# Two-layer differential attention and bidirectional gated recurrence transformer with gated feed-forward

A Trainium2 kernel in Tile, and a series of changes to it. Each change is traced through the code, then its result is given.

Activations stay on chip as xT, with the gain-scaled input held as the float32r pair hh and hl; weights are streamed through raw, split into hi and lo, and multiplied by three matmuls per chunk in mm3. Each of the two layers runs four recurrence heads in hgrn_head, differential attention over four heads, a gated merge and a feed-forward block. PSUM is two pools of four banks: pmain for projections and pside for scores, transposes and norms. In hgrn_head the score matrix A is assembled from levels 64 down to 2 plus two "nr" products, each narrower level overwriting diagonal blocks of the wider one, with the factor tiles sharing four slots of tag fac. Data dependencies and slot releases are tracked automatically, while behind and issue_after add ordering edges by hand.

## The inputs

The reference program's inputs, by name, type and shape:

~~~text
x: float32 [1, 512, 1024]
positions: int32 [1, 512]
w_in: float32 [2, 1024, 6144]
da_lambda: float32 [2, 4, 64]
da_norm: float32 [2, 512]
hg_lb_logits: float32 [2, 2, 512]
hg_norm: float32 [2, 512]
w_a: float32 [2, 512, 1024]
w_b: float32 [2, 512, 1024]
w_o: float32 [2, 1024, 1024]
attn_norm: float32 [2, 1024]
ffn_norm: float32 [2, 1024]
w_gate: float32 [2, 1024, 2816]
w_up: float32 [2, 1024, 2816]
w_down: float32 [2, 2816, 1024]
final_norm: float32 [1024]
~~~

## The kernel

This version passes the check below.

~~~python
import math
from contextlib import ExitStack
import concourse.bass as bass
import concourse.tile as tile
from concourse import mybir
from concourse.masks import make_identity
from concourse._compat import with_exitstack
F32 = mybir.dt.float32
F32R = mybir.dt.float32r
I32 = mybir.dt.int32
I8 = mybir.dt.int8
AF = mybir.ActivationFunctionType
ALU = mybir.AluOpType
AX = mybir.AxisListType
PSUM = bass.MemoryType.PSUM
P = 128
D = 1024
DC = D // P
T = 512
TC = T // P
LAYERS = 2
HEADS = 4
FFN = 2816
FC = FFN // P
EPS = 1e-6
THETA = 500000.0
ROT = 16
FAC = 4
A_Q, A_K, A_V, B_Q, B_FF, B_FB, B_I, B_G, G_A, G_B = (
    0, 512, 1024, 1536, 2048, 2560, 3072, 3584, 4096, 5120)
V_ATT, V_FFN, V_DA, V_HG, V_LB = 0, 16, 32, 40, 48
def _bits(x, n):
    m, e = math.frexp(x)
    return math.ldexp(math.floor(m * (1 << n)), e - n)
@with_exitstack
def kernel_body(
    ctx: ExitStack,
    tc: tile.TileContext,
    x: bass.AP,
    small: bass.AP,
    positions: bass.AP,
    w_in: bass.AP,
    da_lambda: bass.AP,
    w_a: bass.AP,
    w_b: bass.AP,
    w_o: bass.AP,
    w_gate: bass.AP,
    w_up: bass.AP,
    w_down: bass.AP,
    final_norm: bass.AP,
    out: bass.AP,
):
    nc = tc.nc
    PE, DVE, ACT, POOL = nc.tensor, nc.vector, nc.scalar, nc.gpsimd
    load = nc.sync.dma_start
    urgent = tc.high_priority
    def act(o, i, func, bias=None, scale=None, accum=None):
        kw = {}
        if bias is not None:
            kw["bias"] = bias
        if scale is not None:
            kw["scale"] = scale
        if accum is not None:
            kw["accum_out"] = accum
        return ACT.activation(o, i, func, **kw)
    def tt(o, a, b, op):
        return DVE.tensor_tensor(o, a, b, op)
    def stt(o, a, s, b, op0, op1):
        return DVE.scalar_tensor_tensor(o, a, s, b, op0, op1)
    def tsc(o, a, s1, s2, op0, op1=None):
        if op1 is None:
            return DVE.tensor_scalar(o, a, s1, None, op0)
        return DVE.tensor_scalar(o, a, s1, s2, op0, op1)
    def split_act(src, hi, lo):
        return ACT.copy(hi, src), tt(lo, src, hi.bitcast(F32), ALU.subtract)
    def behind(ins, other):
        tc.add_manual_dep(ins.ins, other.ins.name,
                          mybir.DependencyInfo(mybir.DependencyClass.NoSync, mybir.DependencyReason.DATA),
                          reason="keep the tensor engine from waiting")
    cp = ctx.enter_context(tc.tile_pool(name="const", bufs=1))
    wp = ctx.enter_context(tc.tile_pool(name="wraw", bufs=2))
    hp = ctx.enter_context(tc.tile_pool(name="wsplit", bufs=3))
    pm = ctx.enter_context(tc.tile_pool(name="pmain", bufs=4, space=PSUM))
    pside = ctx.enter_context(tc.tile_pool(name="pside", bufs=4, space=PSUM))
    sm = ctx.enter_context(tc.tile_pool(name="small", bufs=2))
    def bank(name="s"):
        return pside.tile([P, T], F32, tag="s", name=name)
    def mbank(name="m"):
        return pm.tile([P, T], F32, tag="m", name=name)
    ident = cp.tile([P, P], F32, name="ident")
    make_identity(nc, ident)
    ones = cp.tile([P, P], F32, name="ones")
    DVE.memset(ones, 1.0)
    ones_r = cp.tile([P, P], F32R, name="ones_r")
    DVE.tensor_copy(ones_r, ones)
    fixed = cp.tile([P, 2], F32, name="fixed")
    eps, one = fixed[:, 0:1], fixed[:, 1:2]
    DVE.memset(eps, EPS)
    DVE.memset(one, 1.0)
    seg = cp.tile([P, 8 * 65], F32, name="seg")
    DVE.memset(seg, 1.0)
    DVE.memset(seg.rearrange("p (b c) -> p b c", c=65)[:, :, 0:1], 0.0)
    masks = cp.tile([P, 5, P], I8, name="masks")
    vecs = cp.tile([P, 64], F32, name="vecs")
    cos = cp.tile([P, TC, 8], F32, name="cos")
    sin = cp.tile([P, TC, 8], F32, name="sin")
    dcoef = cp.tile([P, LAYERS, 2], F32, name="dcoef")
    lbt = cp.tile([P, 8], F32, name="lbt")
    ln1m = cp.tile([P, 8], F32, name="ln1m")
    dgain = cp.tile([P, 8], F32, name="dgain")
    rcol = cp.tile([P, TC], F32, name="rcol")
    rcol8 = cp.tile([P, TC], F32, name="rcol8")
    xT = cp.tile([P, DC, T], F32, name="xT")
    hh = cp.tile([P, DC, T], F32R, tag="hh", name="hh")
    hl = cp.tile([P, DC, T], F32R, tag="hl", name="hl")
    rbc = cp.tile([P, T], F32, name="rbc")
    sacc = cp.tile([P, T], F32, name="sacc")
    ready = {}
    def normed(src, c, gain):
        hi = act(hh[:, c, :], src, AF.Copy, scale=gain)
        return hi, stt(hl[:, c, :], src, gain, hh[:, c, :].bitcast(F32), ALU.mult, ALU.subtract)
    def squares(c, first):
        if first:
            act(sacc, xT[:, c, :], AF.Square)
        else:
            sq = sm.tile([P, T], F32, tag="sq", name="sq")
            act(sq, xT[:, c, :], AF.Square)
            tt(sacc, sacc, sq, ALU.add)
    def absorb(c, gain, first):
        normed(xT[:, c, :], c, gain)
        squares(c, first)
    def rsqrt_mean(o, ps, n):
        act(o, ps, AF.Ln, bias=eps, scale=1.0 / n)
        return act(o, o, AF.Exp, scale=-0.5)
    def row_scale(cols):
        sh = sm.tile([P, T], F32R, tag="sqh", name="sqh", bufs=1)
        sl = sm.tile([P, T], F32R, tag="sql", name="sql", bufs=1)
        _, mark = split_act(sacc, sh, sl)
        ps = bank("ssx")
        behind(PE.matmul(ps, ones_r, sh, start=True, stop=False), mark)
        PE.matmul(ps, ones_r, sl, start=False, stop=True)
        done = rsqrt_mean(rbc, ps, D)
        if cols:
            pt = bank("rt")
            for i in range(TC):
                PE.transpose(pt[:, i * P:(i + 1) * P], rbc[:, i * P:(i + 1) * P], ident)
            DVE.tensor_copy(rcol, pt.rearrange("p (i c) -> p i c", c=P)[:, :, 0])
            tsc(rcol8, rcol, 0.125, None, ALU.mult)
        return done
    def wload(src):
        _, k, c = src.shape
        raw = wp.tile([P, 2048], F32, tag="raw", name="raw")
        v = raw[:, :k * c].rearrange("p (k c) -> p k c", c=c)
        load(v, src)
        return v
    def wsplit(v):
        _, k, c = v.shape
        hi = hp.tile([P, 1024], F32R, tag="hi", name="hi")[:, :k * c].rearrange("p (k c) -> p k c", c=c)
        lo = hp.tile([P, 1024], F32R, tag="lo", name="lo")[:, :k * c].rearrange("p (k c) -> p k c", c=c)
        split_act(v, hi, lo)
        return hi, lo
    def rows(w, k0, nk, c0, n):
        return w[k0 * P:(k0 + nk) * P, c0:c0 + n].rearrange("(k p) c -> p k c", p=P)
    def mm3(ps, lh, ll, rh, rl, start, stop):
        PE.matmul(ps, lh, rh, start=start, stop=False)
        PE.matmul(ps, lh, rl, start=False, stop=False)
        PE.matmul(ps, ll, rh, start=False, stop=stop)
    def project_fm(w, cols, evac, k=DC, ah=None, al=None):
        ah = hh if ah is None else ah
        al = hl if al is None else al
        width = 2048 // k
        i = 0
        while i < len(cols):
            n = 1
            parts = ready.pop(cols[i], None)
            if parts is None:
                while n * P < width and i + n < len(cols) and cols[i + n] == cols[i] + n * P:
                    n += 1
                with urgent():
                    raw = wload(rows(w, 0, k, cols[i], n * P))
            for j in range(n):
                with urgent():
                    wh, wl = parts or wsplit(raw[:, :, j * P:(j + 1) * P])
                ps = mbank()
                for c in range(k):
                    mm3(ps, wh[:, c, :], wl[:, c, :], ah[:, c, :], al[:, c, :], c == 0, c == k - 1)
                with urgent():
                    evac(i + j, ps)
            i += n
    def project_tm(w, c0, evac):
        ps = [mbank() for _ in range(TC)]
        for g in range(2):
            with urgent():
                raw = wload(rows(w, 4 * g, 4, c0, 512))
            for s in range(2):
                with urgent():
                    wh, wl = wsplit(raw[:, 2 * s:2 * s + 2, :])
                for t in range(TC):
                    for j in range(2):
                        c = 4 * g + 2 * s + j
                        tok = slice(t * P, (t + 1) * P)
                        mm3(ps[t], hh[:, c, tok], hl[:, c, tok], wh[:, j, :], wl[:, j, :],
                            c == 0, c == DC - 1)
        for t in range(TC):
            with urgent():
                evac(t, ps[t])
    lnexp = ACT.preload_act_table_set("natural_log_exp_and_others")
    for j in range(5):
        b = 1 << j
        m = masks[:, j, :]
        POOL.memset(m, 1)
        POOL.affine_select(out=m, in_=m, pattern=[[-b, P // b], [0, b]], base=0, channel_multiplier=1,
                           compare_op=ALU.is_ge, fill=0)
        POOL.affine_select(out=m, in_=m, pattern=[[b, P // b], [0, b]], base=b - 1, channel_multiplier=-1,
                           compare_op=ALU.is_ge, fill=0)
    with tc.tile_pool(name="init", bufs=1, reuse_waits="tile") as ip:
        posi = ip.tile([P, TC], I32, name="posi")
        lam = ip.tile([P, 512], F32, name="lam")
        chunks = lambda c, n: load(xT[:, c:c + n, :], x[c * P:(c + n) * P, :].rearrange("(c p) t -> p c t", p=P))
        scale = lambda c, n: norms.extend(normed(xT[:, i, :], i, vecs[:, V_ATT + i:V_ATT + i + 1])
                                          for i in range(c, c + n))
        norms = []
        with urgent():
            ACT.dma_start(vecs, small)
            first = [wp.tile([P, 2048], F32, tag="raw", name="raw")[:, :DC * P].rearrange("p (k c) -> p k c", c=P)
                     for _ in range(2)]
            chunks(0, 1)
            load(first[0][:, 0:4, :], rows(w_in[0], 0, 4, B_FF, P))
            load(first[0][:, 4:8, :], rows(w_in[0], 4, 4, B_FF, P))
            chunks(1, 2)
            chunks(3, 2)
            load(first[1], rows(w_in[0], 0, DC, B_FF + P, P))
            chunks(5, 3)
            load(posi, positions.rearrange("o (c p) -> p (o c)", p=P))
        load(lam, da_lambda.rearrange("l a b -> (l a b)").unsqueeze(0).to_broadcast([P, 512]))
        with urgent():
            for i in range(2):
                ready[B_FF + i * P] = [hp.tile([P, 1024], F32R, tag=tag, name=tag).rearrange("p (k c) -> p k c", c=P)
                                       for tag in ("hi", "lo")]
            def split(i, k0, n):
                hi, lo = ready[B_FF + i * P]
                k = slice(k0, k0 + n)
                norms.append(split_act(first[i][:, k, :], hi[:, k, :], lo[:, k, :]))
            split(0, 0, 4)
            scale(0, 2)
            split(0, 4, 4)
            scale(2, 2)
            split(1, 0, 4)
            scale(4, 2)
            split(1, 4, 4)
            scale(6, 2)
            for a, b in zip(norms, norms[1:]):
                for j in range(2):
                    behind(b[j], a[j])
        with tc.issue_after(norms[-1][1].ins):
            for c in range(DC):
                squares(c, c == 0)
            lv = lam.rearrange("p (g j e) -> p g j e", j=2, e=64)
            lp = ip.tile([P, 4, 64], F32, name="lp")
            tt(lp, lv[:, :, 0, :], lv[:, :, 1, :], ALU.mult)
            ls = ip.tile([P, 4], F32, name="ls")
            DVE.tensor_reduce(ls, lp, AX.X, ALU.add)
            act(ls, ls, AF.Exp)
            for l in range(LAYERS):
                lam_init = 0.8 - 0.6 * math.exp(-0.3 * l)
                DVE.memset(dcoef[:, l, 0:1], 1.0)
                tt(dcoef[:, l, 1:2], ls[:, 2 * l + 1:2 * l + 2], ls[:, 2 * l:2 * l + 1], ALU.subtract)
                tsc(dcoef[:, l, 1:2], dcoef[:, l, 1:2], -lam_init, None, ALU.add)
                tsc(dgain[:, 4 * l:4 * l + 4], vecs[:, V_DA + 4 * l:V_DA + 4 * l + 4],
                    1.0 - lam_init, None, ALU.mult)
            lg = vecs[:, V_LB:V_LB + 16].rearrange("p (d l h) -> p d l h", d=2, l=2)
            sme = ip.tile([P, 2, 2, 4], F32, name="sme")
            smx = ip.tile([P, 2, 4], F32, name="smx")
            tt(smx, lg[:, :, 0, :], lg[:, :, 1, :], ALU.max)
            for l in range(2):
                tt(sme[:, :, l, :], lg[:, :, l, :], smx, ALU.subtract)
            sme_f = sme.rearrange("p d l h -> p (d l h)")
            act(sme_f, sme_f, AF.Exp)
            tt(smx, sme[:, :, 0, :], sme[:, :, 1, :], ALU.add)
            smx_f = smx.rearrange("p d h -> p (d h)")
            DVE.reciprocal(smx_f, smx_f)
            for l in range(2):
                tt(sme[:, :, l, :], sme[:, :, l, :], smx, ALU.mult)
            lbv = lbt.rearrange("p (d h) -> p d h", d=2)
            tt(lbv, sme[:, :, 0, :], sme[:, :, 1, :], ALU.add)
            tt(lbv, lbv, sme[:, :, 0, :], ALU.subtract)
            act(ln1m, lbt, AF.Ln, bias=one, scale=-1.0)
            scaled_in = row_scale(True)
            sins = []
            invf = ip.tile([P, 8], F32, name="invf")
            for i in range(8):
                DVE.memset(invf[:, i:i + 1], THETA ** (-2.0 * i / ROT))
            posf = ip.tile([P, TC], F32, name="posf")
            DVE.tensor_copy(posf, posi)
            ang = ip.tile([P, TC, 8], F32, name="ang")
            tt(ang, posf.unsqueeze(2).to_broadcast([P, TC, 8]),
               invf.unsqueeze(1).to_broadcast([P, TC, 8]), ALU.mult)
            ang = ang.rearrange("p a b -> p (a b)")
            magic = 1.5 * 2.0 ** 23
            tau = 2.0 * math.pi
            c1 = _bits(tau, 8)
            c2 = _bits(tau - c1, 8)
            c3 = _bits(tau - c1 - c2, 8)
            c4 = tau - c1 - c2 - c3
            lim = 3.1415925
            for dst, quarter in ((sin, 0.0), (cos, 0.25)):
                n = ip.tile([P, 32], F32, tag="n", name="n")
                nh = ip.tile([P, 32], F32, tag="nh", name="nh")
                r = ip.tile([P, 32], F32, tag="r", name="r")
                tsc(n, ang, 1.0 / tau, quarter, ALU.mult, ALU.add)
                tsc(n, n, magic, None, ALU.add)
                tsc(n, n, -magic, None, ALU.add)
                tsc(nh, n, 1.0 / 256, magic, ALU.mult, ALU.add)
                tsc(nh, nh, -magic, 256.0, ALU.add, ALU.mult)
                tt(n, n, nh, ALU.subtract)
                stt(r, nh, -c1, ang, ALU.mult, ALU.add)
                for part, c in ((n, c1), (nh, c2), (n, c2), (nh, c3), (n, c3), (nh, c4), (n, c4)):
                    stt(r, part, -c, r, ALU.mult, ALU.add)
                if quarter:
                    tsc(r, r, 0.5 * math.pi, None, ALU.add)
                tsc(r, r, lim, -lim, ALU.min, ALU.max)
                with tc.issue_after(scaled_in.ins):
                    sins.append(act(dst.rearrange("p a b -> p (a b)"), r, AF.Sin))
            with tc.issue_after(sins[-1].ins):
                lnexp = ACT.preload_act_table_set("natural_log_exp_and_others")
    def sigmoid(v):
        act(v, v, AF.Exp, scale=-1.0)
        act(v, v, AF.Ln, bias=one)
        return act(v, v, AF.Exp, scale=-1.0)
    def head_squares(ps):
        sq = sm.tile([P, T], F32, tag="sq", name="hsq")
        act(sq, ps, AF.Square)
        sh = sm.tile([P, T], F32R, tag="sqh", name="sqh", bufs=1)
        sl = sm.tile([P, T], F32R, tag="sql", name="sql", bufs=1)
        first = ACT.copy(sh, sq)
        tt(sl, sq, sh.bitcast(F32), ALU.subtract)
        return (ps, sq, sh, sl), first
    def head_norm(ps, sq, sh, sl, gain, mark):
        ss = bank("hss")
        mm = PE.matmul(ss, ones_r, sh, start=True, stop=False)
        if mark is not None:
            behind(mm, mark)
        PE.matmul(ss, ones_r, sl, start=False, stop=True)
        rsqrt_mean(sq, ss, P)
        stt(sq, ps, gain, sq, ALU.mult, ALU.mult)
        return sq
    def hgrn_head(l, h, q, z, sg, vB, oh, ol, hgp):
        flat = lambda v: v.rearrange("p d c -> p (d c)")
        blocks = lambda v: v.rearrange("p (b c) -> p b c", c=64)
        lk = hgp.tile([P, 2, T], F32, tag="lk", name="lk")
        cum = hgp.tile([P, 2, 8, 65], F32, tag="cum", name="cum")
        DVE.memset(cum[:, :, :, 0:1], 0.0)
        g16 = cum.rearrange("p d b c -> p (d b) c")[:, :, 1:65]
        lk16, z16 = blocks(flat(lk)), blocks(flat(z))
        act(lk, z, AF.Abs)
        act(lk, lk, AF.Exp, scale=-1.0)
        act(lk, lk, AF.Ln, bias=one)
        if l == 0:
            stt(g16, z16, 0.0, lk16, ALU.min, ALU.subtract)
            tt(lk16, g16, z16, ALU.subtract)
        else:
            stt(flat(lk), flat(z), 0.0, flat(lk), ALU.min, ALU.subtract)
            for d in range(2):
                col = slice(4 * d + h, 4 * d + h + 1)
                tsc(lk[:, d, :], lk[:, d, :], ln1m[:, col], None, ALU.add)
            act(g16, lk16, AF.Exp)
            for d in range(2):
                col = slice(4 * d + h, 4 * d + h + 1)
                act(cum[:, d, :, 1:65], cum[:, d, :, 1:65], AF.Ln, bias=lbt[:, col])
            tt(g16, g16, lk16, ALU.max)
            tt(lk, lk, z, ALU.subtract)
        kk = z
        act(kk, lk, AF.Exp)
        k0, k1 = kk[:, 0, :], kk[:, 1, :]
        tt(k0, k0, k1, ALU.add)
        ev = lambda v, i: v.rearrange("p b (c two) -> p b c two", two=2)[:, :, :, i]
        tt(ev(blocks(k1), 1), ev(blocks(lk[:, 0, :]), 0), ev(cum[:, 0, :, 1:65], 1), ALU.add)
        tt(ev(blocks(k1), 0), ev(blocks(lk[:, 1, :]), 1), ev(cum[:, 1, :, 1:65], 0), ALU.add)
        act(k1, k1, AF.Exp)
        tt(kk, kk, q.unsqueeze(1).to_broadcast([P, 2, T]), ALU.mult)
        for d in range(2):
            row = cum[:, d].rearrange("p b c -> p (b c)")
            DVE.tensor_tensor_scan(row, seg, row, 0.0, ALU.mult, ALU.add)
        cf, cb, xb = cum[:, 0, :, 1:65], cum[:, 1, :, 1:65], cum[:, 1, :, 0:64]
        af, ab = blocks(lk[:, 0, :]), blocks(lk[:, 1, :])
        tt(af, af, cf, ALU.subtract)
        tt(ab, ab, xb, ALU.add)
        tot = cum[:, :, :, 64]
        pre = sm.tile([P, 2, 4, 2], F32, tag="pre", name="pre")
        suf = sm.tile([P, 2, 4, 2], F32, tag="suf", name="suf")
        dec = sm.tile([P, 2, 4], F32, tag="dec", name="dec")
        t2 = tot.rearrange("p d (b two) -> p d b two", two=2)
        DVE.memset(pre[:, :, :, 0], 0.0)
        DVE.tensor_copy(pre[:, :, :, 1], t2[:, :, :, 0])
        DVE.tensor_copy(suf[:, :, :, 1], t2[:, :, :, 1])
        tt(suf[:, :, :, 0], t2[:, :, :, 0], t2[:, :, :, 1], ALU.add)
        act(dec, suf[:, :, :, 0], AF.Exp)
        def chunk_states(d):
            f = hgp.tile([P, 2, T], F32, tag="fac", name="fs", bufs=FAC)
            early, late = slice(0, 6), slice(2, 8)
            span = lambda v, r: v[:, d].rearrange("p b two -> p (b two)")[:, r].unsqueeze(2).to_broadcast([P, 6, 64])
            Q, K = blocks(f[:, 0, :]), blocks(f[:, 1, :])
            if d == 0:
                qr, kr = late, early
                tt(Q[:, qr], cf[:, qr], span(pre, qr), ALU.add)
                tt(K[:, kr], af[:, kr], span(suf, kr), ALU.add)
            else:
                qr, kr = early, late
                tt(Q[:, qr], span(suf, qr), xb[:, qr], ALU.subtract)
                tt(K[:, kr], ab[:, kr], span(pre, kr), ALU.add)
            act(Q[:, qr], Q[:, qr], AF.Exp)
            act(K[:, kr], K[:, kr], AF.Exp)
            qc, kc = slice(qr.start * 64, qr.stop * 64), kr.start // 2
            tt(f[:, 0, qc], f[:, 0, qc], q[:, qc], ALU.mult)
            return f, kc
        def turned(f, kc):
            pt = bank("kt")
            for i in range(3):
                c = (kc + i) * P
                PE.transpose(pt[:, i * P:(i + 1) * P], f[:, 1, c:c + P], ident)
            kt = hgp.tile([P, 3, P], F32, tag="kt", name="kt")
            return kt, ACT.copy(kt.rearrange("p i c -> p (i c)"), pt[:, :3 * P])
        def states(d, kt, kc, *marks):
            ps = bank("st")
            for i in range(3):
                mm = PE.matmul(ps[:, i * P:(i + 1) * P], kt[:, i, :], vB[:, kc + i, h * P:(h + 1) * P],
                               start=True, stop=True)
                for mark in marks:
                    behind(mm, mark)
            S = hgp.tile([P, 3, P], F32, tag=f"S{d}", name="S")
            order = (0, 1, 2) if d == 0 else (2, 1, 0)
            for n, i in enumerate(order):
                if n == 0:
                    DVE.tensor_copy(S[:, i, :], ps[:, i * P:(i + 1) * P])
                else:
                    stt(S[:, i, :], S[:, order[n - 1], :], dec[:, d, kc + i:kc + i + 1],
                        ps[:, i * P:(i + 1) * P], ALU.mult, ALU.add)
            return S
        def level(L):
            f = hgp.tile([P, 2, T], F32, tag="fac", name="fl", bufs=FAC)
            Q, K = blocks(f[:, 0, :]), blocks(f[:, 1, :])
            if L == 64:
                side = lambda v, i: v.rearrange("p (b two) c -> p b two c", two=2)[:, :, i]
                of, ob = [tot[:, d].rearrange("p (b two) -> p b two", two=2)[:, :, 0:1].to_broadcast([P, 4, 64])
                          for d in range(2)]
                act(side(Q, 1), side(cf, 1), AF.Exp)
                act(side(K, 1), side(ab, 1), AF.Exp)
                tt(side(Q, 0), ob, side(xb, 0), ALU.subtract)
                tt(side(K, 0), side(af, 0), of, ALU.add)
                act(side(Q, 0), side(Q, 0), AF.Exp)
                mark = act(side(K, 0), side(K, 0), AF.Exp)
            else:
                side = lambda v, i: v.rearrange("p b (n two c) -> p b n two c", two=2, c=L)[:, :, :, i]
                mid = lambda v: side(v, 0)[:, :, :, L - 1:L].to_broadcast([P, 8, 32 // L, L])
                of, ob = mid(cf), mid(cb)
                tt(side(Q, 1), side(cf, 1), of, ALU.subtract)
                tt(side(K, 1), side(ab, 1), ob, ALU.subtract)
                tt(side(Q, 0), ob, side(xb, 0), ALU.subtract)
                tt(side(K, 0), side(af, 0), of, ALU.add)
                mark = act(f, f, AF.Exp)
            tt(f[:, 0, :], f[:, 0, :], q, ALU.mult)
            return f[:, 1, :], f[:, 0, :], mark
        A = hgp.tile([P, TC, P], F32, tag="A", name="A")
        def scores(K, Q, mark):
            ps = bank("sc")
            for s in range(TC):
                c = slice(s * P, (s + 1) * P)
                mm = PE.matmul(ps[:, c], K[:, c], Q[:, c], start=True, stop=True)
                behind(mm, mark)
            return ps.rearrange("p (i c) -> p i c", c=P), mm
        def place(L, pv):
            if L == 64:
                ACT.copy(A, pv)
            elif L >= 16:
                for i in range(64 // L):
                    c = slice(i * 2 * L, (i + 1) * 2 * L)
                    ACT.copy(A[c, :, c], pv[c, :, c])
            else:
                j = (2 * L).bit_length() - 1 if L else 0
                DVE.copy_predicated(A, masks[:, j, :].unsqueeze(1).to_broadcast([P, TC, P]), pv)
        ff, fk = chunk_states(0)
        fb, bk = chunk_states(1)
        kf, _ = turned(ff, fk)
        kb, turn = turned(fb, bk)
        done = None
        for L in (64, 32, 16, 8, 4, 2):
            *kq, mark = level(L)
            if L == 32:
                S = [states(0, kf, fk, turn, mark), states(1, kb, bk, turn, mark)]
            if done is not None:
                place(done[0], scores(*done[1], mark)[0])
            done = (L, kq)
        kh = hgp.tile([P, 2, T], F32R, tag="fac", name="kh", bufs=FAC)
        kl = hgp.tile([P, 2, T], F32R, tag="fac", name="kl", bufs=FAC)
        mark = ACT.copy(kh, kk)
        tt(kl, kk, kh.bitcast(F32), ALU.subtract)
        pv, mark = scores(*done[1], mark)
        place(2, pv)
        for i in (1, 0):
            ps = bank("nr")
            behind(PE.matmul(ps, ones_r, kh[:, i, :], start=True, stop=False), mark)
            PE.matmul(ps, ones_r, kl[:, i, :], start=False, stop=True)
            place(i, ps.rearrange("p (i c) -> p i c", c=P))
        po = bank("po")
        last = None
        for c in range(TC):
            tok = slice(c * P, (c + 1) * P)
            terms = [(vB[:, c, h * P:(h + 1) * P], A[:, c, :])]
            if c < TC - 1:
                terms.insert(0, (S[1][:, c, :], fb[:, 0, tok]))
            if c > 0:
                terms.insert(0, (S[0][:, c - 1, :], ff[:, 0, tok]))
            for i, (a, b) in enumerate(terms):
                mm = PE.matmul(po[:, tok], a, b, start=i == 0, stop=i == len(terms) - 1)
                if last is not None:
                    behind(mm, last)
                last = mm
        g = V_HG + 4 * l + h
        parts, first = head_squares(po)
        with tc.issue_after(first.ins):
            mark = sigmoid(sg)
        o = head_norm(*parts, vecs[:, g:g + 1], mark)
        tt(o, o, sg, ALU.mult)
        split_act(o, oh, ol)
    def rope(v, tp):
        w = v.rearrange("p t (g e) -> p t g e", e=64)
        x1, x2 = w[:, :, :, 0:8], w[:, :, :, 8:16]
        cb = cos.unsqueeze(2).to_broadcast([P, TC, 8, 8])
        sb = sin.unsqueeze(2).to_broadcast([P, TC, 8, 8])
        tmp = tp.tile([P, 2, T], F32, tag="e", name="rp", bufs=2).rearrange("p a (b t g e) -> p (a b) t g e", b=2, t=TC, e=8)
        a, b, c, d = [tmp[:, i] for i in range(4)]
        tt(a, x1, cb, ALU.mult)
        tt(b, x2, sb, ALU.mult)
        tt(c, x2, cb, ALU.mult)
        tt(d, x1, sb, ALU.mult)
        tt(x1, a, b, ALU.subtract)
        tt(x2, c, d, ALU.add)
    def attention(l, aq, ak, avh, avl, oh, ol, ap):
        def operands(h):
            half = [slice(0, 64), slice(64, 128)]
            turned = []
            for src in (aq, ak):
                pt = bank("qkt")
                for t in range(TC):
                    PE.transpose(pt[:, t * P:(t + 1) * P], src[:, t, h * P:(h + 1) * P], ident)
                turned.append(pt)
            q2 = ap.tile([P, 2, T], F32R, tag="q2", name="q2", bufs=1)
            ka = ap.tile([P, 2, T], F32R, tag="ka", name="ka", bufs=1)
            kb = ap.tile([P, 2, T], F32R, tag="kb", name="kb", bufs=1)
            for pt, dst, swapped in ((turned[0], q2, None), (turned[1], ka, kb)):
                for c in range(2):
                    own, other = half[c], half[1 - c]
                    hi = dst[own, c, :]
                    ACT.copy(hi, pt[own, :])
                    mark = tt(dst[other, c, :], pt[own, :], hi.bitcast(F32), ALU.subtract)
                    if swapped is not None:
                        ACT.copy(swapped[other, c, :], pt[own, :])
                        mark = tt(swapped[own, c, :], pt[own, :], hi.bitcast(F32), ALU.subtract)
            return (q2, ka, kb), mark
        def exps(q2, ka, kb, t, mark):
            tok = slice(t * P, (t + 1) * P)
            nm = sm.tile([P, 2], F32, tag="nm", name="nm")
            den = sm.tile([P, 2], F32, tag="den", name="den")
            e = ap.tile([P, 2, T], F32, tag="e", name="e", bufs=2)
            ps = [bank("qk") for c in range(2)]
            for c in range(2):
                mm = PE.matmul(ps[c], q2[:, c, tok], ka[:, c, :], start=True, stop=False)
                if t == 0 and c == 0:
                    behind(mm, mark)
                PE.matmul(ps[c], q2[:, c, tok], kb[:, c, :], start=False, stop=True)
            for c in range(2):
                DVE.tensor_reduce(nm[:, c:c + 1], ps[c], AX.X, ALU.max, negate=True)
                mark = act(e[:, c, :], ps[c], AF.Exp, bias=nm[:, c:c + 1], accum=den[:, c:c + 1])
            return e, den, mark
        def weights(e, den):
            DVE.reciprocal(den, den)
            tt(den, den, dcoef[:, l, :], ALU.mult)
            tsc(e[:, 1, :], e[:, 1, :], den[:, 1:2], None, ALU.mult)
            return stt(e[:, 0, :], e[:, 0, :], den[:, 0:1], e[:, 1, :], ALU.mult, ALU.add)
        def values(h, wh, wl, mark):
            po = bank("ao")
            hc = slice(h * P, (h + 1) * P)
            for s in range(TC):
                if s == 0 and mark is not None:
                    behind(PE.matmul(po, avh[:, s, hc], wh[:, s, :], start=True, stop=False), mark)
                    PE.matmul(po, avh[:, s, hc], wl[:, s, :], start=False, stop=False)
                    PE.matmul(po, avl[:, s, hc], wh[:, s, :], start=False, stop=False)
                else:
                    mm3(po, avh[:, s, hc], avl[:, s, hc], wh[:, s, :], wl[:, s, :], s == 0, s == TC - 1)
            return head_squares(po)[0]
        def finish(h, parts, mark):
            o = head_norm(*parts, dgain[:, 4 * l + h:4 * l + h + 1], mark)
            split_act(o, oh[:, h, :], ol[:, h, :])
        todo = [(h, t) for h in range(HEADS) for t in range(TC)]
        ops, mark = operands(0)
        e, den, _ = exps(*ops, 0, mark)
        for n, (h, t) in enumerate(todo):
            mark = weights(e, den)
            if t == 0:
                if h:
                    parts = values(h - 1, wh, wl, mark)
                wh = ap.tile([P, TC, T], F32R, tag="wh", name="wh", bufs=1)
                wl = ap.tile([P, TC, T], F32R, tag="wl", name="wl", bufs=1)
            elif t == 1 and h:
                finish(h - 1, parts, mark)
            w, mark = e, None
            if n + 1 < len(todo):
                if t == TC - 1:
                    ops, mark = operands(h + 1)
                e, den, mark = exps(*ops, todo[n + 1][1], mark)
            pt = bank("wt")
            for s in range(TC):
                tr = PE.transpose(pt[:, s * P:(s + 1) * P], w[:, 0, s * P:(s + 1) * P], ident)
                if mark is not None:
                    behind(tr, mark)
            tok = slice(t * P, (t + 1) * P)
            split_act(pt.rearrange("p (s c) -> p s c", c=P), wh[:, :, tok], wl[:, :, tok])
        finish(HEADS - 1, values(HEADS - 1, wh, wl, None), None)
    last_silu = None
    for l in range(LAYERS):
        win = w_in[l]
        an = [vecs[:, V_FFN + 8 * l + c:V_FFN + 8 * l + c + 1] for c in range(DC)]
        with ExitStack() as mix:
            gp = mix.enter_context(tc.tile_pool(name=f"mix{l}", bufs=1, reuse_waits="tile"))
            obh = gp.tile([P, HEADS, T], F32R, tag="obh", name="obh")
            obl = gp.tile([P, HEADS, T], F32R, tag="obl", name="obl")
            aq = gp.tile([P, TC, 512], F32, name="aq")
            ak = gp.tile([P, TC, 512], F32, name="ak")
            gb = gp.tile([P, DC, T], F32, name="gb")
            def to_tm(dst, sc):
                return lambda t, ps: act(dst[:, t, :], ps, AF.Copy, scale=sc[:, t:t + 1])
            def scaled(dst):
                return lambda i, ps: tt(dst(i), ps, rbc, ALU.mult)
            def gate_b(i0):
                project_fm(win, [G_B + (i0 + i) * P for i in range(4)], scaled(lambda i: gb[:, i0 + i, :]))
                for i in range(i0, i0 + 4):
                    sigmoid(gb[:, i, :])
            with tc.tile_pool(name=f"hgrn{l}", bufs=2, reuse_waits="tile") as hgp:
                vB = hgp.tile([P, TC, 512], F32, name="vB", bufs=1)
                heads = {}
                def gates_in(h0):
                    for h in (h0, h0 + 1):
                        heads[h] = (hgp.tile([P, T], F32, tag="q", name="q"),
                                    hgp.tile([P, 2, T], F32, tag="z", name="z"),
                                    hgp.tile([P, T], F32, tag="sg", name="sg"))
                    for d, c0 in ((0, B_FF), (1, B_FB)):
                        project_fm(win, [c0 + h0 * P, c0 + (h0 + 1) * P],
                                   scaled(lambda i: heads[h0 + i][1][:, d, :]))
                    project_fm(win, [B_Q + h0 * P, B_Q + (h0 + 1) * P], scaled(lambda i: heads[h0 + i][0]))
                def gates_out(h0):
                    project_fm(win, [B_G + h0 * P, B_G + (h0 + 1) * P], scaled(lambda i: heads[h0 + i][2]))
                def run(h):
                    hgrn_head(l, h, *heads[h], vB, obh[:, h, :], obl[:, h, :], hgp)
                gates_in(0)
                project_tm(win, B_I, to_tm(vB, rcol))
                gates_out(0)
                with tc.issue_after(lnexp.ins):
                    run(0)
                run(1)
                project_tm(win, A_Q, to_tm(aq, rcol8))
                gates_in(2)
                gates_out(2)
                run(2)
                run(3)
                project_tm(win, A_K, to_tm(ak, rcol))
                gate_b(0)
            with tc.tile_pool(name=f"merge{l}", bufs=1, reuse_waits="tile") as gm, ExitStack() as late:
                oah = gm.tile([P, HEADS, T], F32R, name="oah")
                oal = gm.tile([P, HEADS, T], F32R, name="oal")
                avh = gm.tile([P, TC, 512], F32R, name="avh")
                avl = gm.tile([P, TC, 512], F32R, name="avl")
                def values(t, ps):
                    act(avh[:, t, :], ps, AF.Copy, scale=rcol[:, t:t + 1])
                    stt(avl[:, t, :], ps, rcol[:, t:t + 1], avh[:, t, :].bitcast(F32), ALU.mult, ALU.subtract)
                project_tm(win, A_V, values)
                with tc.tile_pool(name=f"attn{l}", bufs=1, reuse_waits="tile") as ap:
                    rope(aq, ap)
                    rope(ak, ap)
                    attention(l, aq, ak, avh, avl, oah, oal, ap)
                    gate_b(4)
                    project_fm(w_b[l], [i * P for i in range(DC)],
                               lambda i, ps: tt(gb[:, i, :], gb[:, i, :], ps, ALU.mult),
                               k=4, ah=obh, al=obl)
                    ga = [gp.tile([P, HEADS, T], F32, tag=tag, name="ga") for tag in ("obh", "obl")]
                    for j in range(2):
                        project_fm(win, [G_A + (4 * j + i) * P for i in range(4)], scaled(lambda i: ga[j][:, i, :]))
                        for i in range(4):
                            sigmoid(ga[j][:, i, :])
                mp = late.enter_context(tc.tile_pool(name=f"mrg{l}", bufs=1, reuse_waits="tile"))
                mh = mp.tile([P, DC, T], F32R, name="mh")
                ml = mp.tile([P, DC, T], F32R, name="ml")
                def merge(i, ps):
                    g = ga[i // 4][:, i % 4, :]
                    tt(g, g, ps, ALU.mult)
                    tt(gb[:, i, :], gb[:, i, :], g, ALU.add)
                    split_act(gb[:, i, :], mh[:, i, :], ml[:, i, :])
                project_fm(w_a[l], [i * P for i in range(DC)], merge, k=4, ah=oah, al=oal)
                def residual(i, ps):
                    tt(xT[:, i, :], xT[:, i, :], ps, ALU.add)
                    absorb(i, an[i], i == 0)
                project_fm(w_o[l], [i * P for i in range(DC)], residual, ah=mh, al=ml)
                row_scale(False)
        with tc.tile_pool(name=f"ffn{l}", bufs=2, reuse_waits="tile") as fp:
            gh = fp.tile([P, FC, T], F32R, name="gh", bufs=1)
            gl = fp.tile([P, FC, T], F32R, name="gl", bufs=1)
            for f0 in range(0, FC, 2):
                with urgent():
                    rg = wload(rows(w_gate[l], 0, DC, f0 * P, 256))
                    ru = wload(rows(w_up[l], 0, DC, f0 * P, 256))
                for f in (f0, f0 + 1):
                    c0 = slice((f - f0) * P, (f - f0 + 1) * P)
                    tmp = []
                    for raw in (rg, ru):
                        with urgent():
                            wh, wl = wsplit(raw[:, :, c0])
                        ps = mbank()
                        for c in range(DC):
                            mm3(ps, wh[:, c, :], wl[:, c, :], hh[:, c, :], hl[:, c, :], c == 0, c == DC - 1)
                        s = fp.tile([P, T], F32, tag=f"gu{len(tmp)}", name="gu")
                        with urgent():
                            tt(s, ps, rbc, ALU.mult)
                            if not tmp:
                                last_silu = act(s, s, AF.Silu)
                        tmp.append(s)
                    with urgent():
                        tt(tmp[0], tmp[0], tmp[1], ALU.mult)
                        split_act(tmp[0], gh[:, f, :], gl[:, f, :])
            with tc.issue_after(last_silu.ins):
                lnexp = ACT.preload_act_table_set("natural_log_exp_and_others")
            groups = [(0, 8), (8, 8), (16, 6)]
            if l < LAYERS - 1:
                nn = [vecs[:, V_ATT + 8 * (l + 1) + c:V_ATT + 8 * (l + 1) + c + 1] for c in range(DC)]
                for c0 in range(0, DC, 2):
                    ps = [mbank(), mbank()]
                    for k0, nk in groups:
                        with urgent():
                            raw = wload(rows(w_down[l], k0, nk, c0 * P, 256))
                        for j in range(2):
                            with urgent():
                                wh, wl = wsplit(raw[:, :, j * P:(j + 1) * P])
                            for k in range(nk):
                                f = k0 + k
                                mm3(ps[j], wh[:, k, :], wl[:, k, :], gh[:, f, :], gl[:, f, :],
                                    f == 0, f == FC - 1)
                    for j in range(2):
                        with urgent():
                            tt(xT[:, c0 + j, :], xT[:, c0 + j, :], ps[j], ALU.add)
                            absorb(c0 + j, nn[c0 + j], c0 + j == 0)
                with tc.issue_after(lnexp.ins):
                    row_scale(True)
            else:
                xt = cp.tile([P, TC, D], F32, tag="hh", name="xt")
                fng = cp.tile([P, D], F32, tag="hl", name="fng")
                load(fng, final_norm.unsqueeze(0).to_broadcast([P, D]))
                for t in range(TC):
                    for half in range(2):
                        pt = bank("xt")
                        for c in range(4):
                            PE.transpose(pt[:, c * P:(c + 1) * P],
                                         xT[:, 4 * half + c, t * P:(t + 1) * P], ident)
                        ACT.copy(xt[:, t, half * 512:(half + 1) * 512], pt)
                ps = [[mbank(), mbank()] if t < 2 else [bank(), bank()] for t in range(TC)]
                order = [(k, t, half) for k in range(FC - 3) for t in range(TC) for half in range(2)]
                order += [(k, t, half) for t in range(TC) for half in range(2) for k in range(FC - 3, FC)]
                sp = {}
                for k, t, half in order:
                    if k not in sp:
                        with urgent():
                            if k % 2 == 0:
                                raw = wload(rows(w_down[l], k, 2, 0, D))
                            sp[k] = wsplit(raw[:, k % 2:k % 2 + 1, :])
                    wh, wl = sp[k]
                    tok, cs = slice(t * P, (t + 1) * P), slice(half * 512, (half + 1) * 512)
                    mm3(ps[t][half], gh[:, k, tok], gl[:, k, tok], wh[:, 0, cs], wl[:, 0, cs],
                        k == 0, k == FC - 1)
                for t in range(TC):
                    ss = sm.tile([P, 2], F32, tag="fss", name="fss")
                    v = [xt[:, t, half * 512:(half + 1) * 512] for half in range(2)]
                    for half in range(2):
                        tt(v[half], v[half], ps[t][half], ALU.add)
                        sq = sm.tile([P, T], F32, tag="sq", name="sqf")
                        act(sq, v[half], AF.Square, accum=ss[:, half:half + 1])
                    tt(ss[:, 0:1], ss[:, 0:1], ss[:, 1:2], ALU.add)
                    for half in range(2):
                        tt(v[half], v[half], fng[:, half * 512:(half + 1) * 512], ALU.mult)
                    with tc.issue_after(lnexp.ins):
                        rsqrt_mean(ss[:, 0:1], ss[:, 0:1], D)
                    act(v[0], v[0], AF.Copy, scale=ss[:, 0:1])
                    tsc(v[1], v[1], ss[:, 0:1], None, ALU.mult)
                    for half in range(2):
                        load(out[0, t * P:(t + 1) * P, half * 512:(half + 1) * 512], v[half])
_INS = ['x', 'small', 'positions', 'w_in', 'da_lambda', 'w_a', 'w_b', 'w_o', 'w_gate', 'w_up', 'w_down', 'final_norm']
_OUTS = [((1, 512, 1024), 'float32')]
def _layout(inputs):
    import numpy as _np
    vectors = [_np.asarray(inputs[name]).reshape(-1, P) for name in (
        "attn_norm", "ffn_norm", "da_norm", "hg_norm", "hg_lb_logits")]
    return dict(inputs, x=_np.asarray(inputs["x"])[0].T, small=_np.concatenate(vectors).T)
def kernel(**inputs):
    import numpy as _np
    import concourse.bacc as _bacc
    import concourse.tile as _tile
    from concourse import mybir as _mybir
    from concourse.bass_utils import run_bass_kernel_spmd as _run
    nc = _bacc.Bacc("TRN2", target_bir_lowering=False, num_devices=1, dynamic_dma_scratch_size=1024)
    inputs = _layout(inputs)
    arrays, args = {}, []
    for name in _INS:
        a = _np.ascontiguousarray(inputs[name])
        arrays[f"in_{name}_dram"] = a
        args.append(nc.dram_tensor(f"in_{name}_dram", a.shape, _mybir.dt.from_np(a.dtype), kind="ExternalInput").ap())
    for i, (shape, dtype) in enumerate(_OUTS):
        dt = _mybir.dt.from_np(_np.dtype(dtype))
        args.append(nc.dram_tensor(f"out_{i}_dram", shape, dt, kind="ExternalOutput").ap())
    with _tile.TileContext(nc) as tc:
        kernel_body(tc, *args)
    r = _run(nc, [arrays], core_ids=[0])
    got = tuple(r.results[0][f"out_{i}_dram"] for i in range(len(_OUTS)))
    return got[0]
~~~

## The check

Each version is built for the chip and then run in the instruction-level simulator with its race detector on. The run must end, and the outputs must be finite and agree with the reference within bounds. A version can fail by a data race (a PSUM bank conflict among them), a semaphore race, a deadlock, NaN or inf, wrong values, a read of memory that it has not written, or a refusal by the build. The simulator fills memory that was never written with NaN and refuses most reads of bytes that still belong to an earlier tile. Tile gives a tile its slot at its first write; tiles of one tag take their slots in the order in which the code first writes them, while other ready work may be reordered; a deadlock over slots is found when the kernel is built.

## Change 1, to the kernel above

~~~diff
--- before.py
+++ after.py
@@ -115,7 +115,6 @@
     hl = cp.tile([P, DC, T], F32R, tag="hl", name="hl")
     rbc = cp.tile([P, T], F32, name="rbc")
     sacc = cp.tile([P, T], F32, name="sacc")
-    ready = {}
     def normed(src, c, gain):
         hi = act(hh[:, c, :], src, AF.Copy, scale=gain)
         return hi, stt(hl[:, c, :], src, gain, hh[:, c, :].bitcast(F32), ALU.mult, ALU.subtract)
@@ -172,15 +171,13 @@
         i = 0
         while i < len(cols):
             n = 1
-            parts = ready.pop(cols[i], None)
-            if parts is None:
-                while n * P < width and i + n < len(cols) and cols[i + n] == cols[i] + n * P:
-                    n += 1
-                with urgent():
-                    raw = wload(rows(w, 0, k, cols[i], n * P))
+            while n * P < width and i + n < len(cols) and cols[i + n] == cols[i] + n * P:
+                n += 1
+            with urgent():
+                raw = wload(rows(w, 0, k, cols[i], n * P))
             for j in range(n):
                 with urgent():
-                    wh, wl = parts or wsplit(raw[:, :, j * P:(j + 1) * P])
+                    wh, wl = wsplit(raw[:, :, j * P:(j + 1) * P])
                 ps = mbank()
                 for c in range(k):
                     mm3(ps, wh[:, c, :], wl[:, c, :], ah[:, c, :], al[:, c, :], c == 0, c == k - 1)
@@ -216,45 +213,43 @@
     with tc.tile_pool(name="init", bufs=1, reuse_waits="tile") as ip:
         posi = ip.tile([P, TC], I32, name="posi")
         lam = ip.tile([P, 512], F32, name="lam")
-        chunks = lambda c, n: load(xT[:, c:c + n, :], x[c * P:(c + n) * P, :].rearrange("(c p) t -> p c t", p=P))
-        scale = lambda c, n: norms.extend(normed(xT[:, i, :], i, vecs[:, V_ATT + i:V_ATT + i + 1])
-                                          for i in range(c, c + n))
-        norms = []
+        raws = []
         with urgent():
             ACT.dma_start(vecs, small)
-            first = [wp.tile([P, 2048], F32, tag="raw", name="raw")[:, :DC * P].rearrange("p (k c) -> p k c", c=P)
-                     for _ in range(2)]
-            chunks(0, 1)
-            load(first[0][:, 0:4, :], rows(w_in[0], 0, 4, B_FF, P))
-            load(first[0][:, 4:8, :], rows(w_in[0], 4, 4, B_FF, P))
-            chunks(1, 2)
-            chunks(3, 2)
-            load(first[1], rows(w_in[0], 0, DC, B_FF + P, P))
-            chunks(5, 3)
+            for c in range(DC):
+                if c % 4 == 0:
+                    raw = wp.tile([P, 2048], F32, tag="raw", name="raw").rearrange("p (k d c) -> p k d c", k=4, d=2)
+                load(xT[:, c, :], x[c * P:(c + 1) * P, :])
+                src = w_in[0][c * P:(c + 1) * P, B_FF:B_FF + 2 * 512].rearrange("p (d c) -> p d c", d=2)[:, :, 0:2 * P]
+                (ACT if c < 2 else nc.sync).dma_start(raw[:, c % 4], src)
+                raws.append(raw[:, c % 4])
             load(posi, positions.rearrange("o (c p) -> p (o c)", p=P))
         load(lam, da_lambda.rearrange("l a b -> (l a b)").unsqueeze(0).to_broadcast([P, 512]))
+        norms = []
+        first = [mbank(), mbank(), bank("m"), bank("m")]
+        for c in range(DC):
+            with urgent():
+                if c % 2 == 0:
+                    hi, lo = [hp.tile([P, 1024], F32R, tag=tag, name=tag).rearrange("p (k d c) -> p k d c", k=2, d=2)
+                              for tag in ("hi", "lo")]
+                wh, wl = hi[:, c % 2], lo[:, c % 2]
+                gain = vecs[:, V_ATT + c:V_ATT + c + 1]
+                norms.append((act(hh[:, c, :], xT[:, c, :], AF.Copy, scale=gain), DVE.tensor_copy(wh, raws[c])))
+                sq = sm.tile([P, T], F32, tag="sq", name="sq") if c else sacc
+                norms.append((act(sq, xT[:, c, :], AF.Square),
+                              stt(hl[:, c, :], xT[:, c, :], gain, hh[:, c, :].bitcast(F32), ALU.mult, ALU.subtract)))
+                norms.append((None, tt(wl, raws[c], wh.bitcast(F32), ALU.subtract)))
+                if c:
+                    norms.append((None, tt(sacc, sacc, sq, ALU.add)))
+            for i in range(4):
+                cs = slice(i % 2 * P, (i % 2 + 1) * P)
+                mm3(first[i], wh[:, i // 2, cs], wl[:, i // 2, cs], hh[:, c, :], hl[:, c, :], c == 0, c == DC - 1)
         with urgent():
-            for i in range(2):
-                ready[B_FF + i * P] = [hp.tile([P, 1024], F32R, tag=tag, name=tag).rearrange("p (k c) -> p k c", c=P)
-                                       for tag in ("hi", "lo")]
-            def split(i, k0, n):
-                hi, lo = ready[B_FF + i * P]
-                k = slice(k0, k0 + n)
-                norms.append(split_act(first[i][:, k, :], hi[:, k, :], lo[:, k, :]))
-            split(0, 0, 4)
-            scale(0, 2)
-            split(0, 4, 4)
-            scale(2, 2)
-            split(1, 0, 4)
-            scale(4, 2)
-            split(1, 4, 4)
-            scale(6, 2)
-            for a, b in zip(norms, norms[1:]):
-                for j in range(2):
-                    behind(b[j], a[j])
+            for j in range(2):
+                queue = [n[j] for n in norms if n[j] is not None]
+                for a, b in zip(queue, queue[1:]):
+                    behind(b, a)
         with tc.issue_after(norms[-1][1].ins):
-            for c in range(DC):
-                squares(c, c == 0)
             lv = lam.rearrange("p (g j e) -> p g j e", j=2, e=64)
             lp = ip.tile([P, 4, 64], F32, name="lp")
             tt(lp, lv[:, :, 0, :], lv[:, :, 1, :], ALU.mult)
@@ -643,9 +638,15 @@
                         heads[h] = (hgp.tile([P, T], F32, tag="q", name="q"),
                                     hgp.tile([P, 2, T], F32, tag="z", name="z"),
                                     hgp.tile([P, T], F32, tag="sg", name="sg"))
-                    for d, c0 in ((0, B_FF), (1, B_FB)):
-                        project_fm(win, [c0 + h0 * P, c0 + (h0 + 1) * P],
-                                   scaled(lambda i: heads[h0 + i][1][:, d, :]))
+                    if first:
+                        with urgent():
+                            for i, ps in enumerate(first):
+                                scaled(lambda _: heads[i % 2][1][:, i // 2, :])(0, ps)
+                        first.clear()
+                    else:
+                        for d, c0 in ((0, B_FF), (1, B_FB)):
+                            project_fm(win, [c0 + h0 * P, c0 + (h0 + 1) * P],
+                                       scaled(lambda i: heads[h0 + i][1][:, d, :]))
                     project_fm(win, [B_Q + h0 * P, B_Q + (h0 + 1) * P], scaled(lambda i: heads[h0 + i][0]))
                 def gates_out(h0):
                     project_fm(win, [B_G + h0 * P, B_G + (h0 + 1) * P], scaled(lambda i: heads[h0 + i][2]))
~~~

The start-up now streams x with the forward and backward gate weights of the first two heads, accumulates four banks in first, and lets gates_in(0) evacuate them in place of its B_FF and B_FB projections. Two things are to be checked: whether the banks in first keep their sums until gates_in(0) without starving row_scale of banks, and whether the queue edges built from norms agree with every data and slot dependency.

first holds two tiles of tag "m" and two of tag "s". Each is [P, T] in F32, one whole 2 KiB bank, with start at c == 0 and stop at c == DC - 1. The four groups interleave, but the Trainium skill's page "PSUM — Partial Sum Buffer" states that a starting matmul clears status bits only in the bank of its own output, so every sum survives. pside has 4 slots: "ssx" and "rt" in row_scale take the remaining two. The evacuation needs rbc, computed from "ssx", and two z tiles, which bufs=2 supplies. Gate i // 2 and head i % 2 index both the weights and the destination.

The ScalarE list has 16 entries and the VectorE list 31, both in loop order. hl follows its hh copy, and each add follows its square. With two sq slots, the square at c = 3 needs the add at c = 1. With three hi slots, the copy at c = 6 needs the matmuls of c = 0 and 1. Every wait points to an earlier trip or to an earlier line of its own trip, so the edges close no circle.

Verdict: it passes the check.

Result: the version passed the check.

## Change 2, on top of change 1

~~~diff
--- before.py
+++ after.py
@@ -389,7 +389,6 @@
         DVE.tensor_copy(pre[:, :, :, 1], t2[:, :, :, 0])
         DVE.tensor_copy(suf[:, :, :, 1], t2[:, :, :, 1])
         tt(suf[:, :, :, 0], t2[:, :, :, 0], t2[:, :, :, 1], ALU.add)
-        act(dec, suf[:, :, :, 0], AF.Exp)
         def chunk_states(d):
             f = hgp.tile([P, 2, T], F32, tag="fac", name="fs", bufs=FAC)
             early, late = slice(0, 6), slice(2, 8)
@@ -477,23 +476,28 @@
         fb, bk = chunk_states(1)
         kf, _ = turned(ff, fk)
         kb, turn = turned(fb, bk)
-        done = None
+        done = late = None
         for L in (64, 32, 16, 8, 4, 2):
             *kq, mark = level(L)
             if L == 32:
+                behind(act(dec, suf[:, :, :, 0], AF.Exp), turn)
                 S = [states(0, kf, fk, turn, mark), states(1, kb, bk, turn, mark)]
+            if late is not None:
+                late = place(*late)
             if done is not None:
-                place(done[0], scores(*done[1], mark)[0])
+                late = (done[0], scores(*done[1], mark)[0])
+                if done[0] >= 16:
+                    late = place(*late)
             done = (L, kq)
         kh = hgp.tile([P, 2, T], F32R, tag="fac", name="kh", bufs=FAC)
         kl = hgp.tile([P, 2, T], F32R, tag="fac", name="kl", bufs=FAC)
+        place(*late)
         mark = ACT.copy(kh, kk)
-        tt(kl, kk, kh.bitcast(F32), ALU.subtract)
-        pv, mark = scores(*done[1], mark)
-        place(2, pv)
+        turn = tt(kl, kk, kh.bitcast(F32), ALU.subtract)
+        place(2, scores(*done[1], mark)[0])
         for i in (1, 0):
             ps = bank("nr")
-            behind(PE.matmul(ps, ones_r, kh[:, i, :], start=True, stop=False), mark)
+            behind(PE.matmul(ps, ones_r, kh[:, i, :], start=True, stop=False), turn)
             PE.matmul(ps, ones_r, kl[:, i, :], start=False, stop=True)
             place(i, ps.rearrange("p (i c) -> p i c", c=P))
         po = bank("po")
~~~

The exponential that writes dec moves to level 32 behind turn, masked placements are deferred by one level through late, and the "nr" matmuls are ordered behind the write of kl. Two things are to be checked: whether every level's scores reach A once and in the original order, and whether kl can get its fac slot without waiting for anything ordered behind its write.

In the loop, `late` stays None through L = 64. At L = 32, 16 and 8 the levels 64, 32 and 16 are scored and placed at once, since done[0] >= 16, and place returns None. At L = 4 level 8 is scored and kept. At L = 2 level 8 is placed and level 4 is scored and kept. place(*late) after the loop places level 4, then come level 2 and the "nr" products 1 and 0. That is eight placements, each once, wide to narrow, and one held bank out of four in pside is the most that deferral costs. dec is written in the L == 32 branch just above states, behind turn, the copy of fb's transposes, which stands above the loop.

Tag fac has 4 slots. ff and fb hold two until the matmuls into po. kh takes the slot of level 4's factors once its scores have run. Level 2's scores are behind mark, the copy into kh, so they run without kl and free level 2's slot. kl takes that slot, and no scores matmul waits for it: the matmuls that read or are ordered behind kl are the "nr" pairs, the first of each reading kh and the second kl.

Verdict: it passes the check.

Result: the version passed the check.

## Change 3, to the kernel above

~~~diff
--- before.py
+++ after.py
@@ -162,10 +162,10 @@
     def rows(w, k0, nk, c0, n):
         return w[k0 * P:(k0 + nk) * P, c0:c0 + n].rearrange("(k p) c -> p k c", p=P)
     def mm3(ps, lh, ll, rh, rl, start, stop):
-        PE.matmul(ps, lh, rh, start=start, stop=False)
+        first = PE.matmul(ps, lh, rh, start=start, stop=False)
         PE.matmul(ps, lh, rl, start=False, stop=False)
-        PE.matmul(ps, ll, rh, start=False, stop=stop)
-    def project_fm(w, cols, evac, k=DC, ah=None, al=None):
+        return first, PE.matmul(ps, ll, rh, start=False, stop=stop)
+    def project_fm(w, cols, evac, k=DC, ah=None, al=None, kept=0, after=None):
         ah = hh if ah is None else ah
         al = hl if al is None else al
         width = 2048 // k
@@ -183,7 +183,9 @@
                     wh, wl = parts or wsplit(raw[:, :, j * P:(j + 1) * P])
                 ps = mbank()
                 for c in range(k):
-                    mm3(ps, wh[:, c, :], wl[:, c, :], ah[:, c, :], al[:, c, :], c == 0, c == k - 1)
+                    mm, _ = mm3(ps, wh[:, c, :], wl[:, c, :], ah[:, c, :], al[:, c, :], c == 0, c == k - 1)
+                    if c == 0 and i + j >= len(cols) - kept:
+                        behind(mm, after)
                 with urgent():
                     evac(i + j, ps)
             i += n
@@ -586,8 +588,8 @@
                     PE.matmul(po, avh[:, s, hc], wl[:, s, :], start=False, stop=False)
                     PE.matmul(po, avl[:, s, hc], wh[:, s, :], start=False, stop=False)
                 else:
-                    mm3(po, avh[:, s, hc], avl[:, s, hc], wh[:, s, :], wl[:, s, :], s == 0, s == TC - 1)
-            return head_squares(po)[0]
+                    _, last = mm3(po, avh[:, s, hc], avl[:, s, hc], wh[:, s, :], wl[:, s, :], s == 0, s == TC - 1)
+            return head_squares(po)[0], last
         def finish(h, parts, mark):
             o = head_norm(*parts, dgain[:, 4 * l + h:4 * l + h + 1], mark)
             split_act(o, oh[:, h, :], ol[:, h, :])
@@ -598,7 +600,7 @@
             mark = weights(e, den)
             if t == 0:
                 if h:
-                    parts = values(h - 1, wh, wl, mark)
+                    parts, _ = values(h - 1, wh, wl, mark)
                 wh = ap.tile([P, TC, T], F32R, tag="wh", name="wh", bufs=1)
                 wl = ap.tile([P, TC, T], F32R, tag="wl", name="wl", bufs=1)
             elif t == 1 and h:
@@ -615,7 +617,9 @@
                     behind(tr, mark)
             tok = slice(t * P, (t + 1) * P)
             split_act(pt.rearrange("p (s c) -> p s c", c=P), wh[:, :, tok], wl[:, :, tok])
-        finish(HEADS - 1, values(HEADS - 1, wh, wl, None), None)
+        parts, last = values(HEADS - 1, wh, wl, None)
+        finish(HEADS - 1, parts, None)
+        return last
     last_silu = None
     for l in range(LAYERS):
         win = w_in[l]
@@ -676,14 +680,15 @@
                 with tc.tile_pool(name=f"attn{l}", bufs=1, reuse_waits="tile") as ap:
                     rope(aq, ap)
                     rope(ak, ap)
-                    attention(l, aq, ak, avh, avl, oah, oal, ap)
+                    last = attention(l, aq, ak, avh, avl, oah, oal, ap)
                     gate_b(4)
                     project_fm(w_b[l], [i * P for i in range(DC)],
                                lambda i, ps: tt(gb[:, i, :], gb[:, i, :], ps, ALU.mult),
                                k=4, ah=obh, al=obl)
                     ga = [gp.tile([P, HEADS, T], F32, tag=tag, name="ga") for tag in ("obh", "obl")]
                     for j in range(2):
-                        project_fm(win, [G_A + (4 * j + i) * P for i in range(4)], scaled(lambda i: ga[j][:, i, :]))
+                        project_fm(win, [G_A + (4 * j + i) * P for i in range(4)], scaled(lambda i: ga[j][:, i, :]),
+                                   kept=2 * j, after=last)
                         for i in range(4):
                             sigmoid(ga[j][:, i, :])
                 mp = late.enter_context(tc.tile_pool(name=f"mrg{l}", bufs=1, reuse_waits="tile"))
~~~

mm3 and values now return matmuls, and project_fm gains kept and after, which order the last two gate projections into ga[1] behind attention's final value matmul. Two things are to be checked: whether that matmul can run without any bank, weight slot or result belonging to the kept projections, and whether every caller of mm3 and values handles the new return values, with last bound on each path taken.

attention takes its banks from pside through bank(), its operands from aq, ak, avh, avl and the pool ap, and its small tiles from sm. The kept projections use mbank() from pmain and the raw, hi and lo slots. With kept=2 and four columns, i + j >= 2 selects columns 2 and 3 of the second G_A call, one raw load of width 256. While their matmuls wait they hold weight slots only, and attention's final value matmul needs wh, wl, avh, avl and the "ao" bank. Its operands were all written by code ahead of the kept projections, and ga[1] is read only by sigmoid and merge. The added edge therefore points one way.

mm3 now returns a pair. project_fm unpacks it, values unpacks it in its else branch, and project_tm and the feed-forward loops discard it. In values only s == 0 with a mark takes the other branch, so s = 3 always binds last. Both calls of values in attention unpack two results. With kept=0 the test is i + j >= len(cols), which never holds, so such a call adds no edge.

Verdict: it passes the check.

Result: the version passed the check.

## Change 4, on top of change 1

~~~diff
--- before.py
+++ after.py
@@ -389,7 +389,6 @@
         DVE.tensor_copy(pre[:, :, :, 1], t2[:, :, :, 0])
         DVE.tensor_copy(suf[:, :, :, 1], t2[:, :, :, 1])
         tt(suf[:, :, :, 0], t2[:, :, :, 0], t2[:, :, :, 1], ALU.add)
-        act(dec, suf[:, :, :, 0], AF.Exp)
         def chunk_states(d):
             f = hgp.tile([P, 2, T], F32, tag="fac", name="fs", bufs=FAC)
             early, late = slice(0, 6), slice(2, 8)
@@ -472,7 +471,7 @@
                     ACT.copy(A[c, :, c], pv[c, :, c])
             else:
                 j = (2 * L).bit_length() - 1 if L else 0
-                DVE.copy_predicated(A, masks[:, j, :].unsqueeze(1).to_broadcast([P, TC, P]), pv)
+                return DVE.copy_predicated(A, masks[:, j, :].unsqueeze(1).to_broadcast([P, TC, P]), pv)
         ff, fk = chunk_states(0)
         fb, bk = chunk_states(1)
         kf, _ = turned(ff, fk)
@@ -481,15 +480,16 @@
         for L in (64, 32, 16, 8, 4, 2):
             *kq, mark = level(L)
             if L == 32:
+                behind(act(dec, suf[:, :, :, 0], AF.Exp), turn)
                 S = [states(0, kf, fk, turn, mark), states(1, kb, bk, turn, mark)]
             if done is not None:
-                place(done[0], scores(*done[1], mark)[0])
+                placed = place(done[0], scores(*done[1], mark)[0])
             done = (L, kq)
         kh = hgp.tile([P, 2, T], F32R, tag="fac", name="kh", bufs=FAC)
         kl = hgp.tile([P, 2, T], F32R, tag="fac", name="kl", bufs=FAC)
-        mark = ACT.copy(kh, kk)
-        tt(kl, kk, kh.bitcast(F32), ALU.subtract)
-        pv, mark = scores(*done[1], mark)
+        ACT.copy(kh, kk)
+        mark = tt(kl, kk, kh.bitcast(F32), ALU.subtract)
+        pv, _ = scores(*done[1], placed)
         place(2, pv)
         for i in (1, 0):
             ps = bank("nr")
@@ -638,15 +638,9 @@
                         heads[h] = (hgp.tile([P, T], F32, tag="q", name="q"),
                                     hgp.tile([P, 2, T], F32, tag="z", name="z"),
                                     hgp.tile([P, T], F32, tag="sg", name="sg"))
-                    if first:
-                        with urgent():
-                            for i, ps in enumerate(first):
-                                scaled(lambda _: heads[i % 2][1][:, i // 2, :])(0, ps)
-                        first.clear()
-                    else:
-                        for d, c0 in ((0, B_FF), (1, B_FB)):
-                            project_fm(win, [c0 + h0 * P, c0 + (h0 + 1) * P],
-                                       scaled(lambda i: heads[h0 + i][1][:, d, :]))
+                    for d, c0 in ((0, B_FF), (1, B_FB)):
+                        project_fm(win, [c0 + h0 * P, c0 + (h0 + 1) * P],
+                                   scaled(lambda i: heads[h0 + i][1][:, d, :]))
                     project_fm(win, [B_Q + h0 * P, B_Q + (h0 + 1) * P], scaled(lambda i: heads[h0 + i][0]))
                 def gates_out(h0):
                     project_fm(win, [B_G + h0 * P, B_G + (h0 + 1) * P], scaled(lambda i: heads[h0 + i][2]))
~~~

The dec exponential moves to level 32, level 2's scores are ordered behind placed and the "nr" matmuls behind kl's write, and gates_in always projects B_FF and B_FB instead of evacuating first. Two things are to be checked: whether kl can get its fac slot without waiting for work ordered behind its write, and whether the banks in first are released for later tiles although nothing reads them.

Tag fac has 4 slots; ff and fb hold two until the matmuls into po. At the end of the loop level 4's and level 2's factors hold the others. The last trip, L = 2, calls place(4, ...), which takes the masked branch with j = 3 and returns its copy_predicated, so placed is an instruction. That instruction needs level 4's scores, which are behind level 2's exponential and not behind kl. Level 2's scores follow placed, finish, and free their slot. kh takes level 4's slot, kl takes level 2's, and no scores matmul waits for kl, only the "nr" matmuls and what follows them. dec is written above states in the L == 32 branch.

Each bank in first is written by 8 × 3 matmuls and read by nothing. A tile's release depends on all its accessors, so the last of these, at c == DC - 1, frees the slot. Meanwhile pmain keeps two slots for projections, and pside keeps two for "ssx" and "rt". gates_in(0) then projects B_FF and B_FB from hh and hl, complete after the start-up loop, and scales them by rbc, giving z the same product.

Verdict: it passes the check.

Result: the version passed the check.

## Change 5, on top of change 1

~~~diff
--- before.py
+++ after.py
@@ -389,7 +389,6 @@
         DVE.tensor_copy(pre[:, :, :, 1], t2[:, :, :, 0])
         DVE.tensor_copy(suf[:, :, :, 1], t2[:, :, :, 1])
         tt(suf[:, :, :, 0], t2[:, :, :, 0], t2[:, :, :, 1], ALU.add)
-        act(dec, suf[:, :, :, 0], AF.Exp)
         def chunk_states(d):
             f = hgp.tile([P, 2, T], F32, tag="fac", name="fs", bufs=FAC)
             early, late = slice(0, 6), slice(2, 8)
@@ -481,14 +480,15 @@
         for L in (64, 32, 16, 8, 4, 2):
             *kq, mark = level(L)
             if L == 32:
+                behind(act(dec, suf[:, :, :, 0], AF.Exp), turn)
                 S = [states(0, kf, fk, turn, mark), states(1, kb, bk, turn, mark)]
             if done is not None:
                 place(done[0], scores(*done[1], mark)[0])
             done = (L, kq)
         kh = hgp.tile([P, 2, T], F32R, tag="fac", name="kh", bufs=FAC)
         kl = hgp.tile([P, 2, T], F32R, tag="fac", name="kl", bufs=FAC)
-        mark = ACT.copy(kh, kk)
-        tt(kl, kk, kh.bitcast(F32), ALU.subtract)
+        ACT.copy(kh, kk)
+        mark = tt(kl, kk, kh.bitcast(F32), ALU.subtract)
         pv, mark = scores(*done[1], mark)
         place(2, pv)
         for i in (1, 0):
~~~

The dec exponential moves to level 32 behind turn, and level 2's scores matmuls are ordered behind the subtraction that writes kl instead of behind the copy into kh. Two things are to be checked: whether dec is written before states reads it, and whether kl can get a fac slot without waiting for the scores matmuls ordered behind its write.

The act on dec is issued in the L == 32 branch directly above the two states calls. It is behind turn, the copy of fb's transposes, and it reads suf, complete since before chunk_states. states reads dec through a tracked dependency, so that place holds.

Tag fac has FAC = 4 slots, first written in the order ff, fb, levels 64 to 2, kh, kl. Two slots circulate beside ff and fb, so kh gets the slot level 4 frees, and the four holders are then ff, fb, level 2's factors and kh. kl needs one of them back.

Level 2's factors are released by its scores matmuls, and each of those is now behind mark, the tt that writes kl. kh is released by the "nr" matmuls, which are behind the last of those scores. ff and fb are released by the matmuls into po, which read A after place(2, pv), again after those scores. All 4 slots wait for scores, scores wait for kl's write, and kl's write waits for a slot: the circle closes in the first head.

Verdict: it deadlocks.

Result: the version deadlocked.

~~~text
DeadlockException: Deadlock detected!
Tile fng_11189 (needed by I-11190, InstDMACopy from kernel.py::755) is waiting for a slot of tag 'hl' of pool 'const' (bufs=1); all of that tag's slots are held by hl_100.
Tile pre_1642 (needed by I-1645, InstMemset from kernel.py::388) is waiting for a slot of tag 'pre' (without tag= or offset=, a tile's tag is its name) of pool 'small' (bufs=2); all of that tag's slots are held by pre_1451, pre_882.
Tile cum_1625 (needed by I-1626, InstMemset from kernel.py::347) is waiting for a slot of tag 'cum' (without tag= or offset=, a tile's tag is its name) of pool 'hgrn0' (bufs=2); all of that tag's slots are held by cum_1434, cum_865.
[cut]
~~~

## Change 6, on top of change 2

~~~diff
--- before.py
+++ after.py
@@ -491,13 +491,13 @@
             done = (L, kq)
         kh = hgp.tile([P, 2, T], F32R, tag="fac", name="kh", bufs=FAC)
         kl = hgp.tile([P, 2, T], F32R, tag="fac", name="kl", bufs=FAC)
-        place(*late)
         mark = ACT.copy(kh, kk)
-        turn = tt(kl, kk, kh.bitcast(F32), ALU.subtract)
-        place(2, scores(*done[1], mark)[0])
+        tt(kl, kk, kh.bitcast(F32), ALU.subtract)
+        pv, mark = scores(*done[1], mark)
+        place(2, pv)
         for i in (1, 0):
             ps = bank("nr")
-            behind(PE.matmul(ps, ones_r, kh[:, i, :], start=True, stop=False), turn)
+            behind(PE.matmul(ps, ones_r, kh[:, i, :], start=True, stop=False), mark)
             PE.matmul(ps, ones_r, kl[:, i, :], start=False, stop=True)
             place(i, ps.rearrange("p (i c) -> p i c", c=P))
         po = bank("po")
~~~

After the level loop, the place(*late) call is removed, and the "nr" matmuls are ordered behind level 2's last scores matmul instead of behind kl's write. Two things are to be checked: whether the "nr" matmuls still wait for kh and kl to be written, and whether the scores that late holds when the loop ends reach A before the matmuls into po read it.

The "nr" pair reads kh[:, i, :] and kl[:, i, :]. Those reads carry tracked dependencies on the copy and the subtraction, whichever matmul the manual edge names. kl itself takes level 2's slot after scores whose manual edge names the copy into kh, not kl's write. This place holds.

In the loop, level 8 is scored at L = 4 and placed at L = 2. That same trip then sets late to (4, scores), and 4 is below 16, so it is kept. The loop ends there, and the remaining placements are 2, 1 and 0. Level 4 has been computed into a bank and never reaches A.

Level 8's placement, mask j = 4, filled the 16 × 16 diagonal blocks. Level 4 would overwrite the 8 × 8 blocks; level 2 overwrites only 4 × 4 blocks. In each 8 × 8 block 32 of 64 entries therefore keep level 8's same-side products, which pair a forward key factor with a backward query factor or the reverse. That is 512 entries per 128-token tile, and the matmuls into po consume them, so every head's output is numerically wrong.

Verdict: it gives wrong values.

Result: the version gave wrong values.

~~~text
output 0 (1, 512, 1024): relative error 2.949e-01 (under 2e-2 is asked for); farthest at (0, 76, 274): 3.437425136566162 for -4.831712245941162
~~~
